# A change to a kernel

A Trainium2 kernel in raw Bass. Each change is traced through the code before it is run; then its result is given, and at the end why.

## The inputs

From the reference program:

~~~python
D_MODEL = 2048
BATCH = 1
SEQ = 256
DEPTH = 1
DEC_BATCH = 8
DEC_SEQ = 8
PAST_LEN = 2048
PAGE_SIZE = 128
C_CONV = 1024
CONV_W = 31
SW_GROUPS = 3
SW_WINDOWS = (128, 512, 2048)
SW_DILATIONS = (1, 4, 16)
SW_SPAN = 128
SW_HG = 4
SW_HD = 128
SW_OUT = SW_HG * SW_HD
SW_BLK = 128
N_MEM = 256
MEM_H = 4
MEM_HD = 256
MEM_W = MEM_H * MEM_HD
N_BRANCH = 3
IN_CONV = 2 * C_CONV
IN_SW = SW_GROUPS * 3 * SW_OUT
IN_MEMQ = MEM_W
IN_GATE = N_BRANCH * D_MODEL
IN_COLS = IN_CONV + IN_SW + IN_MEMQ + IN_GATE
PEER_HEADS = 8
PEER_NKEYS = 128
PEER_N = PEER_NKEYS * PEER_NKEYS
PEER_DKEY = 256
PEER_TOPK = 16
PEER_BLK = 128
EPS = 1e-6
kernel_name = 'hybrid_conv_dilated_mem_peer_step'
~~~

The reference program's inputs, by name, type and shape:

~~~text
x_prompt: float32 [1, 256, 2048]
x_sample: float32 [8, 8, 2048]
mem_prompt: float32 [1, 256, 2048]
state_conv: float32 [1, 8, 30, 1024]
state_sw0_k: float32 [1, 8, 128, 4, 128]
state_sw0_v: float32 [1, 8, 128, 4, 128]
state_sw1_k: float32 [1, 8, 512, 4, 128]
state_sw1_v: float32 [1, 8, 512, 4, 128]
state_sw2_k: float32 [1, 8, 2048, 4, 128]
state_sw2_v: float32 [1, 8, 2048, 4, 128]
cache_mem_k: float32 [1, 8, 256, 4, 256]
cache_mem_v: float32 [1, 8, 256, 4, 256]
norm1_g: float32 [1, 2048]
mem_norm_g: float32 [1, 2048]
w_in: float32 [1, 2048, 13824]
conv_w: float32 [1, 31, 1024]
conv_b: float32 [1, 1024]
conv_ln_g: float32 [1, 1024]
conv_ln_b: float32 [1, 1024]
w_conv_o: float32 [1, 1024, 2048]
sw_q_g: float32 [1, 3, 128]
sw_k_g: float32 [1, 3, 128]
w_sw_o: float32 [1, 512, 2048]
w_mem_k: float32 [1, 2048, 1024]
w_mem_v: float32 [1, 2048, 1024]
mem_q_g: float32 [1, 256]
mem_k_g: float32 [1, 256]
w_mem_o: float32 [1, 1024, 2048]
w_out: float32 [1, 2048, 2048]
norm2_g: float32 [1, 2048]
peer_w_q: float32 [1, 2048, 2048]
peer_k1: float32 [1, 128, 128]
peer_k2: float32 [1, 128, 128]
peer_u: float32 [1, 16384, 2048]
peer_v: float32 [1, 16384, 2048]
~~~

## The kernel

This version passes the check below. Parts that the changes do not touch are left out, as marked.

~~~python
from contextlib import ExitStack
import concourse.bass as bass
from concourse import mybir
F32 = mybir.dt.float32
F32R = mybir.dt.float32r
U32 = mybir.dt.uint32
ALU = mybir.AluOpType
ACT = mybir.ActivationFunctionType
AX = mybir.AxisListType
P = 128
D = 2048
KT = D // P
NP, NB, NS = 256, 8, 8
NT = NP + NB * NS
CC, CW = 1024, 31
CT = CC // P
G, HG = 3, 4
WINDOWS, DILATIONS = (128, 512, 2048), (1, 4, 16)
UNITS = sum(min(r, NS) for r in DILATIONS)
NM, MH, MD = 256, 4, 256
PH, PK, TOPK = 8, 128, 16
# ... lines 22 to 24 left out
OPROJ_BLOCKS, OUT_BLOCKS, WQ_BLOCKS, U_BLOCKS, V_BLOCKS = 40, 32, 32, 256, 256
# ... lines 26 to 30 left out
OUT0 = OPROJ0 + OPROJ_BLOCKS
# ... lines 32 to 72 left out
class Place:
    def __init__(self, const, *terms):
        self.const, self.terms = const, terms
    def __add__(self, k):
        return Place(self.const + k, *self.terms)
    def over(self, d):
        return Place(self.const // d, *[(per // d, reg) for per, reg in self.terms])
    def value(self, scale=1, plus=0):
        total = self.const * scale + plus
        for per, reg in self.terms:
            total = reg * (per * scale) + total
        return total
# ... lines 85 to 87 left out
def build(nc, a, o):
    ctx = ExitStack()
    with ctx:
        def sb(name, shape, dt=F32, scope=ctx):
            return scope.enter_context(nc.sbuf_tensor(name, shape, dt))
        def sem(name):
            return ctx.enter_context(nc.semaphore(name))
# ... lines 95 to 105 left out
        ones = sb("ones", [P, P])
# ... lines 107 to 112 left out
        g1, gm, g2 = param(KT), param(KT), param(KT)
# ... lines 114 to 117 left out
        x_raw = sb("x_raw", [P, KT, NT], scope=low)
        m_raw = sb("m_raw", [P, KT, NM], scope=low)
        sq4 = sb("sq4", [P, 2, 4, NT], scope=low)
        rms_m = sb("rms_m", [P, 2, NM], scope=low)
        rms_x = sb("rms_x", [P, 2, NT], scope=low)
        rms_col = sb("rms_col", [P, 2], scope=low)
        mx_hi = sb("mx_hi", [P, KT, NM], F32R, scope=low)
# ... lines 125 to 129 left out
        mk = sb("mk", [P, 2 * MH, NM], scope=high)
# ... lines 131 to 134 left out
        mx_lo = sb("mx_lo", [P, KT, NM], F32R, scope=ex)
# ... lines 136 to 169 left out
        km = over("km", 97792, [P, 2, 2 * MH * NM])
# ... lines 171 to 177 left out
        acc = over("acc", 0, [P, KT, NT])
        xs2_hi = over("xs2_hi", 20480, [P, KT, NT], F32R)
        xs2_lo = over("xs2_lo", 40960, [P, KT, NT], F32R)
        sqh = over("sqh", 61440, [P, 4, NT])
        rms_h = over("rms_h", 66560, [P, 2, NT])
        xn = over("xn", 20480, [P, KT, NT])
# ... lines 184 to 217 left out
        ps = ctx.enter_context(nc.psum_tensor("ps", [P, 8, 512], F32))
        gates_d = scratch("gates_d", [3 * KT, P, NT])
# ... lines 220 to 228 left out
        sq_done, sq_summed, rooted, normed = sem("sq_done"), sem("sq_summed"), sem("rooted"), sem("normed")
        xs_hi_done, xs_lo_done = sem("xs_hi_done"), sem("xs_lo_done")
        x_hi_half, x_lo_half = sem("x_hi_half"), sem("x_lo_half")
        dve_set = sem("dve_set")
        state_copied, conv_prev_loaded = sem("state_copied"), sem("conv_prev_loaded")
        sig_done = sem("sig_done")
# ... lines 235 to 240 stand in the diff
        vt_turned, vt_copied, new_stored, tails_copied = (
            sem("vt_turned"), sem("vt_copied"), sem("new_stored"), sem("tails_copied"))
        dist_p_loaded, dist_s_loaded = sem("dist_p_loaded"), sem("dist_s_loaded")
# ... lines 244 to 278 left out
        def tile_view(t, i, lo=0, n=NT):
            return t[:, bass.ds(i, 1), lo:lo + n].rearrange("p o n -> p (o n)")
        def strided(view, offset, dims):
            return bass.AP(view.tensor, view.offset + offset, [list(view.ap[0])] + dims)
# ... lines 283 to 298 left out
        def _(sp):
            def load(src, i, n):
                if n.const >= 4 or n.terms:
                    sp.wait_ge(lo_done, n.value(plus=-3))
                sp.dma_start(raw[:, n.const % 4, :],
                             src[bass.ds(i, 1)].rearrange("o p n -> (o p) n")).then_inc(raw_loaded[n.const % 4], 16)
            def rest_of_stage(src, base, blocks):
                with sp.Fori(1, blocks // 4) as i:
                    for r in range(4):
                        load(src, i * 4 + r, Place(base + r, (4, i)))
            def first_of_stage(src, base):
                for r in range(4):
                    load(src, r, Place(base + r))
# ... lines 312 to 347 left out
            with sp.Fori(1, OPROJ_BLOCKS // 4) as i:
                for r in range(4):
                    load(gates, i * 4 + (GATE_BLOCKS + r), Place(OPROJ0 + r, (4, i)))
            for name, base, blocks in (("w_out", OUT0, OUT_BLOCKS), ("w_q", WQ0, WQ_BLOCKS)):
# ... lines 352 to 391 left out
        def _(pool):
# ... lines 393 to 398 left out
            def keep(g, name, b, part, parts):
                batch, n = WINDOWS[g] * HG * P, (WINDOWS[g] - NS) * HG * P // parts
                at = b * batch + part * n
                src = a[f"sw{g}_{name}"].rearrange("b n -> (b n)")[bass.ds(at + NS * HG * P, n)]
                dst = o[f"sw{g}_{name}"].rearrange("b n -> (b n)")[bass.ds(at, n)]
                pool.dma_start(dst.rearrange("(c n) -> c n", c=16), src.rearrange("(c n) -> c n", c=16)
                               ).then_inc(state_copied, 16)
            def keep_state(name, tile, tiles):
                with pool.Fori(0, NB) as b:
# ... lines 408 to 410 left out
                    with pool.Fori(0, 4) as part:
# ... lines 412 to 441 left out
            for g in range(G):
                for part, name in enumerate("kv"):
                    src = new_d[part].rearrange("(b t) c -> b t c", b=NB)[:, :, g * HG * P:(g + 1) * HG * P]
                    dst = o[f"sw{g}_{name}"].rearrange("b (l c) -> b l c", c=HG * P)[:, WINDOWS[g] - NS:, :]
                    pool.dma_start(dst, src).then_inc(tails_copied, 16)
# ... lines 447 to 456 left out
            for s in gates_stored:
                pool.wait_ge(s, 16 * (3 * KT // 2))
            pool.wait_ge(osw_lo_done, 1)
            pool.dma_start(acc[:], a["xT"]).then_inc(acc_loaded, 16)
            by_tile = gates_d.rearrange("(b m) p n -> m p b n", b=3)
            for m in range(KT):
# ... lines 463 to 465 left out
            for m in range(2 * KT):
                pool.wait_ge(bank_free, taken(OUT_T + m))
                keep_piece("v", KT + m)
            pool.memset(acc_s[NB * NS:P, :], 0.0).then_inc(upper_set, 1)
            for part, table in enumerate((a["u_rows"], a["v_rows"])):
                for j in range(SLOTS):
# ... lines 472 to 476 left out
                    pool.indirect_dma_start(
                        out=rows[:, m % ROWS, :], out_offset=None, in_=table,
                        in_offset=bass.IndirectOffsetOnAxis(ap=idx[:, j:j + 1], axis=0)
# ... lines 480 to 485 left out
        def _(act):
            A = act.activation
            def split_hi(n):
                s = n.const % 4
                act.wait_ge(raw_loaded[s], n.over(4).value(16, 16))
                if n.const >= 4 or n.terms:
# ... lines 492 to 500 stand in the diff
                    last = A(mx_hi[:, k, :], m_raw[:, k, :], ACT.Identity, scale=gm[:, k:k + 1])
                last.then_inc(m_hi_done, 1)
            act.dma_start(prm[:], a["params"]).then_inc(prm_loaded, 16)
# ... lines 504 to 512 left out
            split_hi(Place(2))
            split_hi(Place(3))
            for t in range(MEMK_BLOCKS // 2):
                if t < 2:
# ... lines 517 to 523 stand in the diff
                    if t == 2:
                        act.wait_ge(x_loaded, 16)
# ... lines 526 to 532 stand in the diff
                split_hi(Place(MEMV0 + 4 + r))
                if r == 2:
                    act.wait_ge(normed, 2)
                    A(xs_hi[:, 0:8, :], x_raw[:, 0:8, :], ACT.Copy).then_inc(x_hi_half, 1)
                if r == 5:
                    A(xs_hi[:, 8:16, :], x_raw[:, 8:16, :], ACT.Copy).then_inc(xs_hi_done, 1)
            with act.Fori(0, CT // 2) as i:
                for u in range(2):
# ... lines 541 to 544 left out
                    A(sig[:], ps[:, 2 * u + 1, 0:NT], ACT.Sigmoid).then_inc(sig_done, 1)
            with act.Fori(0, 22) as i:
# ... lines 547 to 551 left out
            def gate(t, per=0, i=None):
# ... lines 553 to 557 left out
                A(gate_st[:, t % 2, :], ps[:, t % 2, 0:NT], ACT.Sigmoid).then_inc(bank_free, 1)
                if per:
                    act.wait_ge(bank_free, i * per + taken(GATE_T + t))
                    dst = gates_d[bass.ds(i * per + t, 1)].rearrange("o p n -> (o p) n")
# ... lines 562 to 567 left out
            for c in range(2):
                if c:
                    act.wait_ge(ln_summed, 2)
                A(qk_sq[:], cc[:, 4 * c:4 * c + 4, :], ACT.Square).then_inc(ln_squared, 1)
            gate(0)
            act.wait_ge(ln_summed, 3)
            A(rms_c[:, 0, :], ps[:, 3, 0:NT], ACT.Sqrt, bias=EPS, scale=1.0 / CC).then_inc(ln_rooted, 1)
            for c in range(2):
                act.wait_ge(ln_summed, 3 + c)
                A(qk_sq[:, :, 0:NM], mk[:, 4 * c:4 * c + 4, :], ACT.Square).then_inc(ln_squared, 1)
            gate(1)
            act.wait_ge(ln_summed, 5)
            A(qk_r[:, :, 0:NM].rearrange("p (b h) n -> p b h n", b=2),
              ps[:, 4:6, :].rearrange("p b (h n) -> p b h n", h=2), ACT.Sqrt, bias=EPS, scale=1.0 / MD
              ).then_inc(ln_rooted, 1)
            def squares(k):
# ... lines 584 to 590 stand in the diff
                elif k % 2:
                    scale, bias = 1.0 / P, EPS
                A(r_row[rows_of, :], ps[rows_of, 2, 0:NT], ACT.Sqrt, bias=bias, scale=scale).then_inc(rooted, 1)
            squares(0)
# ... lines 595 to 603 left out
            for ct in range(CT):
                A(cc[:, ct, :], cc[:, ct, :], ACT.Silu, bias=lnb[:, ct:ct + 1], scale=lng[:, ct:ct + 1])
            gate(11)
            act.drain()
            S0, S1 = slice(0, G * P), slice(G * P, G * (P + NP))
            def window_exp(h):
                act.wait_ge(a_biased, h + 1)
                for qb, cols in enumerate((S0, S1)):
                    e = A(sS[:, cols], sS[:, cols], ACT.Exp, bias=stat[:, qb:qb + 1], accum_out=stat[:, 2 + qb:3 + qb])
# ... lines 613 to 617 left out
            def memory_exp(h):
                act.wait_ge(m_maxed, h + 1)
                at, st = 512 * (h % 2), 8 + 8 * (h % 2)
                for qb in range(2):
                    e = A(sS[:, at + qb * NM:at + (qb + 1) * NM], ps[:, 2, qb * NM:(qb + 1) * NM], ACT.Exp,
# ... lines 623 to 627 left out
            def sample_exp(i):
                act.wait_ge(s_maxed, i + 1)
                for b in range(4):
                    bias = s_stat(i, 2)[:, b:b + 1]
                    A(near(b, 0, NP), near(b, 0, NP), ACT.Exp, bias=bias, accum_out=s_stat(i, 3)[:, b:b + 1])
                    e = A(far(b, 0, P + NEW), far(b, 0, P + NEW), ACT.Exp, bias=bias,
                          accum_out=s_stat(i, 4)[:, b:b + 1])
                e.then_inc(s_exped, 1)
            def sample_memory_exp(i):
# ... lines 637 to 639 left out
                for b in range(4):
                    e = A(sS[:, b * NM:(b + 1) * NM], ps[:, km_bank(4 * i + b), b % 2 * NM:(b % 2 + 1) * NM], ACT.Exp,
# ... lines 642 to 658 left out
            A(xs_hi[:, 0:CT, :], cc[:], ACT.Copy).then_inc(xs_hi_done, 1)
            act.wait_ge(s_kept, 2)
            A(xs_hi[:, CT:2 * CT, :], hb[:, 36:44, :], ACT.Copy).then_inc(xs_hi_done, 1)
            A(osw_hi[:], hb[:, 8:8 + HG, :], ACT.Copy).then_inc(osw_hi_done, 1)
            with act.Fori(0, 2) as i:
                n = Place(OPROJ0, (20, i))
                for m in range(KT // 2):
                    for r in range(3 if m % 2 == 0 else 2):
                        split_hi(n + ((m // 2) * 5 + (0 if m % 2 == 0 else 3) + r + 4))
                    act.wait_ge(merged, i * 8 + (m + 1))
                    A(tile_view(xs2_hi, i * 8 + m), mt[:, 3, :], ACT.Copy).then_inc(merged_hi, 1)
            with act.Fori(0, OUT_BLOCKS // 4) as i:
# ... lines 671 to 679 stand in the diff
                A(xs_hi[:, 4 * c:4 * c + 4, :], xn[:, 4 * c:4 * c + 4, :], ACT.Copy).then_inc(xs_hi_done, 1)
            def top_gates(step):
                act.wait_ge(t_picked, step + 1)
                for t in range(5):
                    e = A(ce[:, t, :], cv[:, t, :], ACT.Exp, bias=tz[:, t:t + 1], accum_out=tz[:, 5 + t:6 + t])
# ... lines 685 to 689 left out
            for w in range(KT):
# ... lines 691 to 693 left out
            def gate_hot(m):
# ... lines 695 to 697 left out
                for t in range(2, 4):
                    tok = slice(4 * m + t, 4 * m + t + 1)
                    A(hot[:, m % 2, 1, t, :], iota[:], ACT.Abs, bias=T[:, 1, tok], scale=-1.0)
                act.drain()
                for t in range(2, 4):
                    tok = slice(4 * m + t, 4 * m + t + 1)
                    last = A(hot[:, m % 2, 1, t, :], hot[:, m % 2, 1, t, :], ACT.Relu, bias=T[:, 2, tok],
# ... lines 705 to 716 left out
            def make_hi(i):
# ... lines 718 to 720 left out
                A(cf_hi[:, i % 3, :], cf[:, i % 3, :], ACT.Copy).then_inc(c_hi, 1)
            for k in range(P):
                next_hi(U0 + 2 * k + 4)
                if group_at(k) is not None:
# ... lines 725 to 729 left out
                A(gelu_st[:, slot, k % 2, :], ps[:, k % 2, 0:NP], ACT.Gelu_apprx_tanh).then_inc(bank_free, 1)
                if group_at(k - 1) is not None:
# ... lines 732 to 736 left out
                if k == DOT_U + DOT_TILES + 2:
                    act.wait_ge(row_used, SLOTS)
                    A(dots_g[:], dots[:], ACT.Gelu_apprx_tanh).then_inc(dots_gelu, 1)
# ... lines 740 to 753 left out
        def _(dve):
            TT, STT, TS = dve.tensor_tensor, dve.scalar_tensor_tensor, dve.tensor_scalar
            def move(out, src):
                return TS(out, src, 1.0, None, ALU.mult)
            def split_lo(n):
                s = n.const % 4
                dve.wait_ge(hi_done, n.value(plus=1))
                TT(w_lo[:, s, :], raw[:, s, :], w_hi[:, s, :].bitcast(F32), ALU.subtract).then_inc(lo_done, 1)
            def ended(n):
                dve.wait_ge(w_released, n.value(plus=1))
            def scale_by_norm(dst, src, gain, root, cols, first, tiles):
                for k in range(first, first + tiles):
                    last = STT(out=dst[:, k, :], in0=src[:, k, :], scalar=gain[:, k:k + 1], in1=root[:, 1, 0:cols],
# ... lines 767 to 773 left out
            dve.memset(ones[:], 1.0).then_inc(dve_set, 1)
# ... lines 775 to 777 left out
                for k in range(4 * c, 4 * c + 4):
                    last = STT(out=mx_lo[:, k, :], in0=m_raw[:, k, :], scalar=gm[:, k:k + 1],
                               in1=mx_hi[:, k, :].bitcast(F32), op0=ALU.mult, op1=ALU.subtract)
                last.then_inc(m_lo_done, 1)
# ... lines 782 to 787 stand in the diff
            split_lo(Place(1))
            memory_lo(2)
            memory_lo(3)
            split_lo(Place(2))
            split_lo(Place(3))
            for t in range(MEMK_BLOCKS // 2):
                split_lo(Place(2 * t + 4))
                if t == 2:
                    dve.wait_ge(m_root, 1)
                    dve.reciprocal(rms_m[:, 1, :], rms_m[:, 0, :]).then_inc(m_root, 1)
                    dve.drain()
                    keep_key(0)
                    keep_key(1)
                if t == 6:
                    dve.wait_ge(rooted, 2)
                    dve.reciprocal(rms_x[:, 1, :], rms_x[:, 0, :])
# ... lines 804 to 809 stand in the diff
                if t >= 2:
                    keep_key(t)
                if t == 7:
                    scale_by_norm(x_raw, x_raw, g1, rms_x, NT, 6, 10).then_inc(normed, 1)
            for r in range(MEMV_BLOCKS):
                split_lo(Place(MEMV0 + 4 + r))
                if r in (3, 6):
# ... lines 817 to 819 left out
                    TT(xs_lo[:, half, :], x_raw[:, half, :], xs_hi[:, half, :].bitcast(F32), ALU.subtract
                       ).then_inc(done, 1)
                if r % 8 == 7:
                    i = r // 8
                    ended(Place(MEMV0 + r))
                    dve.drain()
# ... lines 826 to 830 left out
            with dve.Fori(0, CT // 2) as i:
                for u in range(2):
# ... lines 833 to 836 left out
                    TT(tile_view(ue, i * 2 + u, CW - 1, NP), ps[:, 2 * u, 0:NP], sig[:, 0:NP], ALU.mult)
                    TT(ue[:, bass.ds(i * 2 + u, 1), PW:].rearrange("p o (b w) -> p (o b) w", b=NB)[:, :, CW - 1:SWD],
# ... lines 839 to 842 left out
            with dve.Fori(0, 2) as i:
                for pair in range(CT // 4):
                    def tap_view(cx, w):
                        ct = i * (CT // 2) + cx
                        sample = ue[:, bass.ds(ct, 1), PW:].rearrange("p o (b w) -> p (o b) w", b=NB)
                        return (tile_view(cc, ct, 0, NP), tile_view(ue, ct, w, NP),
                                cc[:, bass.ds(ct, 1), NP:NT].rearrange("p o (b t) -> p (o b) t", b=NB),
                                sample[:, :, w:w + NS], cw[:, bass.ds(i * (CT // 2 * CW) + (cx * CW + w), 1)])
                    for r in range(TAP_STEPS):
                        split_lo(Place(PROJ0 + 4 * CT + 4 + pair * TAP_STEPS + r, (TAP_STEPS * CT // 4, i)))
                        for w in range(r * CW // TAP_STEPS, (r + 1) * CW // TAP_STEPS):
                            dve.drain()
                            for cx in (2 * pair, 2 * pair + 1):
                                out_p, in_p, out_s, in_s, tap = tap_view(cx, w)
                                if w == 0:
                                    bias = cb[:, bass.ds(i * (CT // 2) + cx, 1)]
                                    TS(out_p, in_p, tap, bias, ALU.mult, ALU.add)
                                    last = TS(out_s, in_s, tap, bias, ALU.mult, ALU.add)
                                else:
                                    STT(out=out_p, in0=in_p, scalar=tap, in1=out_p, op0=ALU.mult, op1=ALU.add)
                                    last = STT(out=out_s, in0=in_s, scalar=tap, in1=out_s, op0=ALU.mult, op1=ALU.add)
# ... lines 864 to 870 left out
            dve.drain()
# ... lines 872 to 874 left out
            STT(out=cc[:], in0=strided(ps[:, 2, :], 0, [[0, CT], [1, NT]]), scalar=-1.0 / CC, in1=cc[:],
                op0=ALU.mult, op1=ALU.add).then_inc(ln_centered, 1)
# ... lines 877 to 879 left out
            dve.drain()
            TT(cc[:], cc[:], strided(rms_c[:, 1, :], 0, [[0, CT], [1, NT]]), ALU.mult).then_inc(ln_scaled, 1)
            gate(1)
            dve.wait_ge(ln_rooted, 2)
            dve.reciprocal(qk_r[:, :, 0:NM], qk_r[:, :, 0:NM])
            dve.drain()
            for h in range(MH):
                for half in range(2):
                    t = mk[:, 2 * h + half, :]
                    last = STT(out=t, in0=t, scalar=mkg[:, half:half + 1], in1=qk_r[:, h, 0:NM],
# ... lines 890 to 915 left out
            for g in range(G):
                for f in range(4):
                    m = 4 * g + f
                    dve.wait_ge(vt_turned, m + 1)
                    if f < 2:
                        dst = vnp[:, f, g * HG:(g + 1) * HG, :].rearrange("p h d -> p (h d)")
                        src = ps[:, 2 + f, :]
                    else:
                        dst = nnew[:, f - 2, g * HG * P:(g + 1) * HG * P]
                        src = ps[0:NB * NS, 2 + f, :]
                    dve.tensor_copy(dst, src).then_inc(vt_copied, 1)
            gate(11)
            def negmax(out, src):
                return dve.tensor_reduce(out, src, AX.X, ALU.max, negate=True)
            def window_softmax(h):
                dve.wait_ge(a_scored, h + 1)
                for g in range(G):
# ... lines 933 to 935 left out
                    src = ps[:, 3 + g // 2, (g % 2) * NP:(g % 2 + 1) * NP]
                    STT(out=sS[:, G * P + g * NP:G * P + (g + 1) * NP], in0=dpr[:, 1, g, :], scalar=m, in1=src,
                        op0=ALU.mult, op1=ALU.add)
                dve.drain()
# ... lines 940 to 943 left out
                dve.drain()
# ... lines 945 to 950 left out
            def memory_softmax(h):
# ... lines 952 to 956 left out
                dve.drain()
# ... lines 958 to 986 left out
            def sample_max(i):
                dve.wait_ge(kv_used, KV_SLOTS + 4 * UNITS * (i + 1))
                scores = ps[:, 5, :]
                TT(four(near(0, 0, NP), NP), strided(scores, 0, [[6 * P, 2], [3 * P, 2], [1, NP]]),
                   strided(dsm[:, 0:NP], 0, [[0, 2], [0, 2], [1, NP]]), ALU.add)
                TT(four(far(0, 0, P), P), strided(scores, NP, [[6 * P, 2], [3 * P, 2], [1, P]]),
                   strided(dsm[:, NP:G * P], 0, [[0, 2], [0, 2], [1, P]]), ALU.add)
                dve.tensor_copy(four(far(0, P, P + NEW), NEW),
                                strided(pTs[i][:, :, :, :, :], 0, [[8 * HG * NS, 2], [4 * HG * NS, 2], [1, NEW]]))
                dve.drain()
                negmax(s_stat(i, 0).rearrange("p (a b) -> p a b", a=2), four(near(0, 0, NP), NP))
                negmax(s_stat(i, 1).rearrange("p (a b) -> p a b", a=2), four(far(0, 0, P + NEW), P + NEW))
                dve.drain()
                TT(s_stat(i, 2), s_stat(i, 0), s_stat(i, 1), ALU.min).then_inc(s_maxed, 1)
# ... lines 1001 to 1005 left out
            def sample_out(i):
                TT(s_stat(i, 5), s_stat(i, 3), s_stat(i, 4), ALU.add)
                dve.drain()
                dve.reciprocal(s_stat(i, 6), s_stat(i, 5))
                dve.drain()
# ... lines 1011 to 1033 left out
            def sample_memory_out(i):
                dve.reciprocal(n_stat(i, 2), n_stat(i, 1))
                dve.drain()
# ... lines 1037 to 1043 left out
            def sample_memory_keep(i):
                dve.wait_ge(n_back, i + 1)
                for c in range(2):
                    cols = slice(NP + 32 * i + 16 * c, NP + 32 * i + 16 * (c + 1))
                    for dt in range(2):
                        move(hb[:, 36 + dt:43 + dt:2, cols].rearrange("p h (b t) -> p b h t", b=2),
# ... lines 1050 to 1052 left out
            dve.drain()
# ... lines 1054 to 1086 left out
            TT(xs_lo[:, 0:CT, :], cc[:], xs_hi[:, 0:CT, :].bitcast(F32), ALU.subtract).then_inc(xs_lo_done, 1)
            dve.wait_ge(xs_hi_done, 4)
            TT(xs_lo[:, CT:2 * CT, :], hb[:, 36:44, :], xs_hi[:, CT:2 * CT, :].bitcast(F32), ALU.subtract
               ).then_inc(xs_lo_done, 1)
            dve.wait_ge(osw_hi_done, 1)
            TT(osw_lo[:], hb[:, 8:8 + HG, :], osw_hi[:].bitcast(F32), ALU.subtract).then_inc(osw_lo_done, 1)
            with dve.Fori(0, 2) as i:
                n = Place(OPROJ0, (20, i))
                for m in range(KT // 2):
# ... lines 1096 to 1101 left out
                    TT(mt[:, 0, :], gl[:, u, 0, :], ps[:, 2 + 3 * u, 0:NT], ALU.mult)
                    TT(mt[:, 1, :], gl[:, u, 1, :], ps[:, 4 + 3 * u, 0:NT], ALU.mult)
                    TT(mt[:, 2, :], gl[:, u, 2, :], ps[:, 3 + 3 * u, 0:NT], ALU.mult).then_inc(o_taken, 1)
                    dve.drain()
                    TT(mt[:, 0, :], mt[:, 0, :], mt[:, 1, :], ALU.add)
                    dve.drain()
                    TT(mt[:, 3, :], mt[:, 0, :], mt[:, 2, :], ALU.add).then_inc(merged, 1)
                    dve.wait_ge(merged_hi, i * 8 + (m + 1))
                    TT(tile_view(xs2_lo, i * 8 + m), mt[:, 3, :], tile_view(xs2_hi, i * 8 + m).bitcast(F32),
                       ALU.subtract).then_inc(merged_lo, 1)
            def add_tiles(n, m):
                split_lo(n + 4)
                split_lo(n + 5)
                ended(n + 1)
# ... lines 1116 to 1124 stand in the diff
            for c in range(4):
                scale_by_norm(xn, acc, g2, rms_h, NT, 4 * c, 4).then_inc(normed, 1)
            for c in range(4):
                part = slice(4 * c, 4 * c + 4)
                dve.wait_ge(xs_hi_done, 5 + c)
                TT(xs_lo[:, part, :], xn[:, part, :], xs_hi[:, part, :].bitcast(F32), ALU.subtract
# ... lines 1131 to 1149 left out
            def select(step):
                bank = 5 if step % 2 else 2
                scores = [ps[:, bank + n // 4, (n % 4) * PK:(n % 4 + 1) * PK] for n in range(10)]
# ... lines 1153 to 1158 left out
                dve.drain()
# ... lines 1160 to 1166 left out
                dve.drain()
# ... lines 1168 to 1171 left out
                dve.drain()
# ... lines 1173 to 1176 left out
                TT(tS[:].rearrange("p t (a b) -> p t a b", a=TOPK),
                   strided(tv[:, :, :], 0, [[2 * TOPK, 5], [1, TOPK], [0, TOPK]]),
                   strided(tv[:, :, :], TOPK, [[2 * TOPK, 5], [0, TOPK], [1, TOPK]]), ALU.add)
                dot_between(step)
                dve.drain()
# ... lines 1182 to 1186 left out
                dve.drain()
# ... lines 1188 to 1194 left out
                dve.drain()
# ... lines 1196 to 1200 left out
                dve.drain()
                for t in range(5):
                    dve.max_index(ci[:, t, 8:16], cv[:, t, 8:16], tW[:, wide[t]])
                dve.drain()
# ... lines 1205 to 1207 left out
                dve.drain()
                dve.tensor_copy(cabf[:], cab[:])
                dve.drain()
                for half in range(2):
                    TT(eq[:], strided(iota16[:, :], 0, [[0, 5], [0, TOPK], [1, TOPK]]),
                       strided(cabf[:, :, :, :], half * 5 * TOPK, [[TOPK, 5], [1, TOPK], [0, TOPK]]), ALU.is_equal)
                    next_lo()
                    dve.drain()
                    TT(eq[:], eq[:], strided(tif[:, :, :], half * TOPK, [[2 * TOPK, 5], [0, TOPK], [1, TOPK]]),
                       ALU.mult)
                    dot_between(step)
                    dve.drain()
                    dve.tensor_reduce(R[:, half, :, step, :], eq[:], AX.X, ALU.add)
                    next_lo()
                    dve.drain()
                part = slice(step * TOPK, (step + 1) * TOPK)
                STT(out=idxf[:, part], in0=R[:, 0, 4, step, :], scalar=float(PK), in1=R[:, 1, 4, step, :],
                    op0=ALU.mult, op1=ALU.add)
                dve.wait_ge(t_exped, step + 1)
                dve.reciprocal(tz[:, 10:15], tz[:, 5:10])
                dve.drain()
                dve.tensor_copy(idx[:, part], idxf[:, part]).then_inc(idx_set, 1)
                TT(R[:, 2, :, step, :], ce[:], strided(tz[:, :], 10, [[1, 5], [0, TOPK]]), ALU.mult
# ... lines 1231 to 1253 left out
            def set_tokens():
# ... lines 1255 to 1258 left out
                dve.drain()
                TS(minus_g[:], T[:, 2, :], -1.0, None, ALU.mult).then_inc(t_set, 1)
            def set_hot(m):
                dve.wait_ge(hot_used, m + 1)
                TT(hot[:, m % 2, 0], strided(iota[:, :], 0, [[0, 4], [1, PK]]),
# ... lines 1264 to 1268 left out
            def make_c(i):
# ... lines 1270 to 1272 left out
                TT(cf[:, i % 3, :].rearrange("p (b t) -> p b t", t=32),
                   actc[:, c, i % CHUNK, :].rearrange("p (b t) -> p b t", t=32), gc[:, c, :, i % CHUNK, :], ALU.mult
                   ).then_inc(c_made, 1)
            def make_lo(i):
# ... lines 1277 to 1279 left out
                TT(cf_lo[:, i % 3, :], cf[:, i % 3, :], cf_hi[:, i % 3, :].bitcast(F32), ALU.subtract).then_inc(c_lo, 1)
            for k in range(first_u, P):
# ... lines 1282 to 1286 left out
                if group_at(k) is not None:
# ... lines 1288 to 1295 left out
            TT(coef[:], R[:, 2, 4, :, :].rearrange("p s k -> p (s k)"), dots_g[:], ALU.mult)
            dve.wait_ge(upper_set, 1)
            for i in range(P):
# ... lines 1299 to 1303 left out
                for j in due(i, ACC_V, ACC_TILES, 0, SLOTS):
                    m = SLOTS + j
                    dve.wait_ge(row_loaded[m % ROWS], 16 * (m // ROWS + 1))
                    dve.drain()
                    last = STT(out=acc_s[:], in0=rows[:, m % ROWS, :], scalar=coef[:, j:j + 1], in1=acc_s[:],
                               op0=ALU.mult, op1=ALU.add)
                    last.then_inc(row_used, 1)
                    if j == SLOTS - 1:
                        dve.drain().then_inc(sample_done, 1)
                if i == P - 2:
                    dve.wait_ge(upper_moved, 16)
                    TT(acc_s[0:NB * NS, :], acc_s[0:NB * NS, :], y_up[:], ALU.add).then_inc(sample_done, 1)
# ... lines 1316 to 1319 left out
        def _(pe):
# ... lines 1321 to 1324 left out
            def stream(n, out, hi, lo, first, start, stop, cols=NT, tiles=8, at=0):
                s = n.const % 4
                for k in range(tiles):
                    w = slice((at + k) * P, (at + k + 1) * P)
                    last = three(out, w_hi[:, s, w], w_lo[:, s, w], hi[:, first + k, 0:cols], lo[:, first + k, 0:cols],
# ... lines 1330 to 1333 left out
            def project(n, tile, bank, hi, lo, cols=NT, second_half=None):
                pe.wait_ge(bank_free, tile.value(plus=1))
                for half in range(2):
                    split_done(n + half)
                    if half and second_half:
                        pe.wait_ge(*second_half)
                    stream(n + half, ps[:, bank, 0:cols], hi, lo, 8 * half, half == 0, half == 1, cols
                           ).then_inc(w_released, 1)
            pe.sem_inc(kv_used, KV_SLOTS)
# ... lines 1343 to 1352 stand in the diff
                    pe.wait_ge(bank_free, t - 1)
                for half in range(2):
                    n = Place(MEMK0 + 2 * t + half)
                    split_done(n)
                    if t == 0:
# ... lines 1358 to 1375 stand in the diff
                    n = Place(MEMV0 + r, (8, i))
                    split_done(n)
                    for kk in range(2):
                        k, w = 2 * r + kk, slice(kk * 512, (kk + 1) * 512)
                        for tt in range(2):
                            t = slice(tt * P, (tt + 1) * P)
                            last = three(ps[:, tt, :], mx_hi[:, k, t], mx_lo[:, k, t], w_hi[:, r % 4, w],
                                         w_lo[:, r % 4, w], k == 0, k == KT - 1)
# ... lines 1384 to 1386 left out
            with pe.Fori(0, CT // 2) as i:
# ... lines 1388 to 1390 left out
            with pe.Fori(0, PROJ_BLOCKS // 4 - CT) as i:
# ... lines 1392 to 1397 left out
            for ct in range(CT):
                last = pe.matmul(ps[:, 2, 0:NT], ones[:], cc[:, ct, :], start=ct == 0, stop=ct == CT - 1)
            last.then_inc(ln_summed, 1)
            gate(0)
            for c in range(2):
                pe.wait_ge(ln_squared, c + 1)
                for k in range(4):
                    last = pe.matmul(ps[:, 3, 0:NT], ones[:], qk_sq[:, k, :],
# ... lines 1406 to 1408 left out
            for c in range(2):
                pe.wait_ge(ln_squared, 2 + c + 1)
                for h in range(2):
                    for half in range(2):
                        last = pe.matmul(ps[:, 4 + c, h * NM:(h + 1) * NM], ones[:], qk_sq[:, 2 * h + half, 0:NM],
                                         start=half == 0, stop=half == 1)
                last.then_inc(ln_summed, 1)
            def row_sums(k):
                pe.wait_ge(sq_done, 8 + k + 1)
                for t in range(HG):
# ... lines 1419 to 1421 left out
                    last = pe.matmul(ps[32 * head:32 * head + 32, 2, 0:NT], ones[:, 0:32], qk_sq[:, t, :],
                                     start=first, stop=final, tile_position=(0, 32 * head))
                last.then_inc(sq_summed, 1)
# ... lines 1425 to 1437 left out
            for g in range(G):
                for f in range(4):
# ... lines 1440 to 1442 left out
                    for h in range(HG):
                        tile = g * 12 + (4 if f == 2 else 8) + h
                        cols = slice(f * P, (f + 1) * P) if f < 2 else slice(NP, NT)
                        rows = cols.stop - cols.start
                        last = pe.transpose(ps[0:rows, 2 + f, h * P:(h + 1) * P], hb[:, tile, cols], ident[:])
# ... lines 1448 to 1495 left out
            def sample_turn(i):
                pe.wait_ge(s_exped, i + 1)
                for b in range(4):
                    if b == 3:
                        pe.wait_ge(pt_copied, 4 * i + 1)
                    bank = 5 + b % 3
# ... lines 1502 to 1504 left out
                    pe.transpose(ps[0:NEW, bank, 3 * P:4 * P], far(b, P, P + NEW), ident[:]).then_inc(s_turned, 1)
# ... lines 1506 to 1518 left out
            def window_turn(h):
# ... lines 1520 to 1522 left out
                for c in range(2 * G):
                    src = sS[:, (G + c) * P:(G + c + 1) * P]
                    last = pe.transpose(ps[:, 3 + c // 3, (c % 3) * P:(c % 3 + 1) * P], src, ident[:])
# ... lines 1526 to 1535 left out
            def memory_scores(h):
# ... lines 1537 to 1541 left out
                for qb in range(2):
                    for half in range(2):
                        last = pe.matmul(ps[:, 2, qb * NM:(qb + 1) * NM], hb[:, 36 + 2 * h + half, qb * P:(qb + 1) * P],
                                         km[:, 0, (2 * h + half) * NM:(2 * h + half + 1) * NM],
                                         start=half == 0, stop=half == 1)
                last.then_inc(m_scored, 1)
            def memory_turn(h):
# ... lines 1549 to 1552 left out
                for qb in range(2):
                    for st in range(2):
                        src = sS[:, at + qb * NM + st * P:at + qb * NM + (st + 1) * P]
                        last = pe.transpose(ps[:, 3, st * NP + qb * P:st * NP + (qb + 1) * P], src, ident[:])
# ... lines 1557 to 1568 left out
            def sample_memory(n):
# ... lines 1570 to 1576 left out
                cols = slice(b % 2 * NM, (b % 2 + 1) * NM)
                for half in range(2):
                    for h in range(MH):
                        at = (2 * h + half) * NM if n < NB else half * MH * MD + h * MD
                        mine = hb[:, 36 + 2 * h + half, own(b)] if n < NB else pm[:, b, half, h, :]
                        last = pe.matmul(ps[32 * h:32 * h + NS, km_bank(b), cols], mine, km[:, n % 2, at:at + NM],
                                         start=half == 0, stop=half == 1, tile_position=(0, 32 * h))
                last.then_inc(km_used, 1)
            def sample_memory_turn(i):
                pe.wait_ge(n_exped, i + 1)
                for b in range(4):
                    for st in range(2):
                        at = b % 2 * NM + st * P
                        last = pe.transpose(ps[:, km_bank(4 * i + b), at:at + P],
                                            sS[:, b * NM + st * P:b * NM + (st + 1) * P], ident[:])
# ... lines 1592 to 1627 left out
            pe.wait_ge(bank_free, taken(GATE_T + 3 * KT - 1))
            pe.wait_ge(xs_lo_done, 3)
            with pe.Fori(0, 2) as i:
                for pair in range(KT // 4):
# ... lines 1632 to 1645 left out
                                pe.wait_ge(xs_lo_done, 4)
                            stream(n + r, ps[:, 2 + 3 * u + branch, 0:NT], xs_hi, xs_lo, 8 * branch, True, True
                                   ).then_inc(w_released, 1)
# ... lines 1649 to 1669 stand in the diff
            last.then_inc(h_turned, 1)
            def turn_sample():
                pe.wait_ge(h_kept, 1)
                for k in range(KT):
# ... lines 1674 to 1678 left out
            def score(step):
# ... lines 1680 to 1683 left out
                bank = 5 if step % 2 else 2
                for t in range(5):
                    for half, keys in enumerate((k1T, k2T)):
                        n = 2 * t + half
                        cols = slice(n % 4 * PK, (n % 4 + 1) * PK)
                        if t < 4:
                            last = pe.matmul(ps[:, bank + n // 4, cols],
                                             q[:, 4 * step + 2 * (t % 2) + half, t // 2 * P:(t // 2 + 1) * P], keys,
                                             start=True, stop=True)
                        else:
                            for c in range(2):
                                rows_of = slice(c * NB * NS, (c + 1) * NB * NS)
                                last = pe.matmul(ps[rows_of, bank + n // 4, cols],
# ... lines 1697 to 1700 left out
            for w in range(KT):
# ... lines 1702 to 1725 left out
            for k in range(P):
# ... lines 1727 to 1733 left out
                if group_at(k - 1) is not None:
                    spread(group_at(k - 1))
            pe.wait_ge(g_spread, GROUPS + 2)
            for bank in (2, 3, 4, 5, 6, 7, 0, 1):
                if bank == 0:
                    pe.wait_ge(bank_free, taken(V_T - 2))
                if bank == 1:
                    pe.wait_ge(bank_free, taken(V_T - 1))
                r, t, u = bank // 4, bank // 2 % 2, bank % 2
                for c in range(4):
                    pe.matmul(ps[:, bank, c * P:(c + 1) * P], acc[:, 8 * r + 4 * u + c, t * P:(t + 1) * P], ident[:],
# ... lines 1745 to 1759 left out
def _lay_out(inp):
# ... lines 1761 to 1781 left out
    conv_o = inp["w_conv_o"][0].reshape(8, P, KT, P).transpose(2, 1, 0, 3).reshape(KT, P, BLK)
    mem_o = inp["w_mem_o"][0].reshape(8, P, KT, P).transpose(2, 1, 0, 3).reshape(KT, P, BLK)
    sw_o = inp["w_sw_o"][0].reshape(4, P, KT // 2, 2, P).transpose(2, 1, 3, 0, 4).reshape(KT // 2, P, BLK)
# ... lines 1785 to 1863 left out
~~~

## The check

Each version is built for the chip and then run in the instruction-level simulator with its race detector on. The run must end, and the outputs must be finite and agree with the reference within bounds. A version can fail by a data race, a semaphore race, a deadlock, NaN or inf, wrong values, a read of memory that it has not written, or a refusal by the build. The simulator fills memory that was never written with NaN and refuses most reads of bytes that still belong to an earlier tile.

## Change 1, to the kernel above

~~~diff
--- before.py
+++ after.py
@@ -235,6 +235,7 @@
         gates_stored = [sem("gates_stored0"), sem("gates_stored1")]
         conv_done, ln_summed, ln_centered = sem("conv_done"), sem("ln_summed"), sem("ln_centered")
         ln_squared, ln_rooted, ln_scaled = sem("ln_squared"), sem("ln_rooted"), sem("ln_scaled")
+        sq_added, sqh_done, sqh_added = sem("sq_added"), sem("sqh_done"), sem("sqh_added")
         mk_ready, row_ready, row_spread = sem("mk_ready"), sem("row_ready"), sem("row_spread")
         conv_stored, mem_stored, kp_stored, vp_stored = (
             sem("conv_stored"), sem("mem_stored"), sem("kp_stored"), sem("vp_stored"))
@@ -492,9 +493,11 @@
                     act.wait_ge(w_released, n.value(plus=-3))
                 A(w_hi[:, s, :], raw[:, s, :], ACT.Copy).then_inc(hi_done, 1)
             def square(n, src, cols):
-                if n >= 2:
-                    act.wait_ge(sq_summed, n - 1)
-                A(sq4[:, n % 2, :, 0:cols], src[:, n % 4 * 4:n % 4 * 4 + 4, :], ACT.Square).then_inc(sq_done, 1)
+                if n == 4:
+                    act.wait_ge(sq_summed, 1)
+                elif n % 4 >= 2:
+                    act.wait_ge(sq_added, n - 1 - n // 4)
+                A(sq4[:, min(n % 4, 1), :, 0:cols], src[:, n % 4 * 4:n % 4 * 4 + 4, :], ACT.Square).then_inc(sq_done, 1)
             def memory_hi(c):
                 act.wait_ge(m_loaded[c], 16)
                 for k in range(4 * c, 4 * c + 4):
@@ -517,7 +520,7 @@
                     square(2 * t, m_raw, NM)
                     square(2 * t + 1, m_raw, NM)
                 if t == 2:
-                    act.wait_ge(sq_summed, 4)
+                    act.wait_ge(sq_summed, 1)
                     A(rms_m[:, 0, :], ps[:, 2, 0:NM], ACT.Sqrt, bias=EPS, scale=1.0 / D).then_inc(m_root, 1)
                 split_hi(Place(2 * t + 4))
                 if t in (2, 4):
@@ -526,7 +529,7 @@
                     square(t + 2, x_raw, NT)
                     square(t + 3, x_raw, NT)
                 if t == 6:
-                    act.wait_ge(sq_summed, 8)
+                    act.wait_ge(sq_summed, 2)
                     A(rms_x[:, 0, :], ps[:, 3, 0:NT], ACT.Sqrt, bias=EPS, scale=1.0 / D).then_inc(rooted, 2)
                 split_hi(Place(2 * t + 5))
             for r in range(MEMV_BLOCKS):
@@ -584,7 +587,7 @@
                 first = (k // 2) * 12 + (k % 2) * HG if k < 2 * G else 36 + (k - 2 * G) * HG
                 A(qk_sq[:], hb[:, first:first + HG, :], ACT.Square).then_inc(sq_done, 1)
             def root(k):
-                act.wait_ge(sq_summed, 8 + k + 1)
+                act.wait_ge(sq_summed, 2 + k + 1)
                 rows_of, scale, bias = (slice(0, P), 1.0, P * EPS)
                 if k >= 2 * G:
                     rows_of, bias = slice(0, P // 2), MD * EPS
@@ -671,9 +674,9 @@
                 for r in range(4):
                     split_hi(Place(OUT0 + 4 + r, (4, i)))
                 act.wait_ge(bank_free, i * 2 + taken(OUT_T + 1))
-                act.wait_ge(sq_summed, i + 16)
-                A(sqh[:, 0:2, :], acc[:, bass.ds(i * 2, 2), :], ACT.Square).then_inc(sq_done, 1)
-            act.wait_ge(sq_summed, 24)
+                act.wait_ge(sqh_added, i + 1)
+                A(sqh[:, 2:4, :], acc[:, bass.ds(i * 2, 2), :], ACT.Square).then_inc(sqh_done, 1)
+            act.wait_ge(sq_summed, 2 + 2 * G + 2 + 1)
             A(rms_h[:, 0, :], ps[:, 2, 0:NT], ACT.Sqrt, bias=EPS, scale=1.0 / D).then_inc(rooted, 1)
             for c in range(4):
                 act.wait_ge(normed, 11 + c)
@@ -782,6 +785,10 @@
             def keep_key(t):
                 ended(Place(MEMK0 + 2 * t + 1))
                 TT(mk[:, t, :], ps[:, (0, 1, 6, 7)[t % 4], 0:NM], rms_m[:, 1, :], ALU.mult).then_inc(bank_free, 1)
+            def add_squares(n, cols):
+                dve.wait_ge(sq_done, n + 1)
+                dve.drain()
+                TT(sq4[:, 0, :, 0:cols], sq4[:, 0, :, 0:cols], sq4[:, 1, :, 0:cols], ALU.add).then_inc(sq_added, 1)
             memory_lo(0)
             split_lo(Place(0))
             memory_lo(1)
@@ -804,6 +811,14 @@
                     dve.drain()
                     scale_by_norm(x_raw, x_raw, g1, rms_x, NT, 0, 6)
                 split_lo(Place(2 * t + 5))
+                if t < 2:
+                    if t:
+                        add_squares(2, NM)
+                    add_squares(2 * t + 1, NM)
+                if t in (2, 4):
+                    if t == 4:
+                        add_squares(6, NT)
+                    add_squares(t + 3, NT)
                 if t == 3:
                     dve.wait_ge(r_turned_m, 1)
                     dve.tensor_copy(rms_col[:], strided(ps[:, 5, :], 0, [[P, 2]]))
@@ -1116,9 +1131,14 @@
                 t = tile_view(acc, m)
                 TT(t, t, ps[:, (n.const // 2) % 2, 0:NT], ALU.add).then_inc(bank_free, 1)
             dve.wait_ge(acc_loaded, 16)
-            with dve.Fori(0, OUT_BLOCKS // 4) as i:
-                for j in range(2):
-                    add_tiles(Place(OUT0 + 2 * j, (4, i)), i * 2 + j)
+            dve.memset(sqh[:, 0:2, :], 0.0).then_inc(sqh_added, 1)
+            for j in range(2):
+                add_tiles(Place(OUT0 + 2 * j), j)
+            with dve.Fori(1, OUT_BLOCKS // 4) as i:
+                add_tiles(Place(OUT0, (4, i)), i * 2)
+                dve.wait_ge(sqh_done, i)
+                TT(sqh[:, 0:2, :], sqh[:, 0:2, :], sqh[:, 2:4, :], ALU.add).then_inc(sqh_added, 1)
+                add_tiles(Place(OUT0 + 2, (4, i)), i * 2 + 1)
             dve.wait_ge(rooted, 11)
             dve.reciprocal(rms_h[:, 1, :], rms_h[:, 0, :])
             dve.drain()
@@ -1343,10 +1363,9 @@
             pe.sem_inc(hot_used, 2)
             pe.wait_ge(dve_set, 1)
             def sum_squares(n, bank, cols):
-                pe.wait_ge(sq_done, n + 1)
+                pe.wait_ge(sq_added, 3 * n + 3)
                 for k in range(4):
-                    last = pe.matmul(ps[:, bank, 0:cols], ones[:], sq4[:, n % 2, k, 0:cols],
-                                     start=n % 4 == 0 and k == 0, stop=n % 4 == 3 and k == 3)
+                    last = pe.matmul(ps[:, bank, 0:cols], ones[:], sq4[:, 0, k, 0:cols], start=k == 0, stop=k == 3)
                 last.then_inc(sq_summed, 1)
             for t in range(MEMK_BLOCKS // 2):
                 if t >= 4:
@@ -1358,18 +1377,16 @@
                         pe.wait_ge(m_lo_done, 2 * half + 2)
                     stream(n, ps[:, (0, 1, 6, 7)[t % 4], 0:NM], mx_hi, mx_lo, 8 * half, half == 0, half == 1, NM
                            ).then_inc(w_released, 1)
-                if t < 2:
-                    sum_squares(2 * t, 2, NM)
-                    sum_squares(2 * t + 1, 2, NM)
+                if t == 1:
+                    sum_squares(0, 2, NM)
                 if t == 2:
                     pe.wait_ge(m_root, 2)
                     pe.wait_ge(const_loaded, 16 * 4)
                     for tt in range(2):
                         last = pe.transpose(ps[:, 5, tt * P:(tt + 1) * P], rms_m[:, 1, tt * P:(tt + 1) * P], ident[:])
                     last.then_inc(r_turned_m, 1)
-                if t in (3, 5):
-                    sum_squares(t + 1, 3, NT)
-                    sum_squares(t + 2, 3, NT)
+                if t == 5:
+                    sum_squares(1, 3, NT)
             with pe.Fori(0, 2) as i:
                 pe.wait_ge(bank_free, i * 2 + (MEMV_T + 2))
                 for r in range(8):
@@ -1649,21 +1666,17 @@
             pe.wait_ge(merged_lo, KT // 2)
             def out_tile(i, j):
                 project(Place(OUT0 + 2 * j, (4, i)), Place(OUT_T + j, (2, i)), j, xs2_hi, xs2_lo)
-            def pair_sums(p, i=None):
-                pe.wait_ge(sq_done, p + 17 if i is None else i + (p + 17))
-                for k in range(2):
-                    last = pe.matmul(ps[:, 2, 0:NT], ones[:], sqh[:, k, :], start=i is None and p == 0 and k == 0,
-                                     stop=p == KT // 2 - 1 and k == 1)
-                last.then_inc(sq_summed, 1)
             for t in range(4):
                 project(Place(OUT0 + 2 * t), Place(OUT_T + t), t % 2, xs2_hi, xs2_lo, second_half=(merged_lo, KT))
-                if t == 2:
-                    pair_sums(0)
             with pe.Fori(2, KT // 2) as i:
                 out_tile(i, 0)
-                pair_sums(-1, i)
                 out_tile(i, 1)
-            pair_sums(KT // 2 - 1)
+            pe.wait_ge(sqh_added, KT // 2)
+            for k in range(4):
+                if k == 2:
+                    pe.wait_ge(sqh_done, KT // 2)
+                last = pe.matmul(ps[:, 2, 0:NT], ones[:], sqh[:, k, :], start=k == 0, stop=k == 3)
+            last.then_inc(sq_summed, 1)
             pe.wait_ge(bank_free, taken(OUT_T + KT - 1))
             for k in range(KT):
                 last = pe.transpose(ps[0:NB * NS, 4 + k // 4, k % 4 * P:(k % 4 + 1) * P], acc[:, k, NP:NT], ident[:])
~~~

### Trace

1. The hunks, in order.
 - Semaphores: `sq_added`, `sqh_done` and `sqh_added` are created.
 - ACT `square(n)`: slot becomes `min(n % 4, 1)` of `sq4`. The wait becomes `sq_summed >= 1` for n=4, and `sq_added >= n - 1 - n // 4` for n%4 in {2,3}.
 - ACT memory root: waits `sq_summed >= 1` (was 4), reading bank 2. ACT x root: waits 2 (was 8), reading bank 3.
 - ACT `root(k)`: waits `2 + k + 1`.
 - ACT output stage: squares go to `sqh[:, 2:4]`, with waits on `sqh_added` and increments of `sqh_done`. The last root waits `sq_summed >= 11` when G=3.
 - DVE: `add_squares` is added, called at the end of trips t=0, 1, 2, 4 of the key loop.
 - DVE output stage: a memset of `sqh[:, 0:2]`, the first trip peeled, and an add in each later trip.
 - PE `sum_squares`: one group per input, waiting `sq_added >= 3n + 3`, called at t=1 and t=5.
 - PE output stage: `pair_sums` is replaced by one four-matmul group in bank 2 after the loop.

2. Slots and `sq_added` values. Squares 0 to 7 write slots 0,1,1,1,0,1,1,1. The DVE adds come as n = 1, 2, 3, 5, 6, 7, giving `sq_added` = 1 to 6. Square 2 waits 1 (add 1), square 3 waits 2 (add 2), square 6 waits 4 (add 5), and square 7 waits 5 (add 6). PE waits 3 and 6. Every wait names the add that frees slot 1, so the numbers match the data.

3. Are the buffers race free under these waits? Square 4 overwrites slot 0 after `sq_summed >= 1`, which follows the PE read. Square 5 follows square 4 on ACT, and that PE read itself waited for `sq_added >= 3`, so add 3 had read slot 1. `add_squares` reads slot 0 written by the previous add on the same engine. The Trainium skill's VectorE page warns that a plain start-to-start gap does not make such a read safe; here `dve.drain()` stands between, explicitly waiting for the engine to go idle. The memory question closes on that line. The operands are SBUF float32 on VectorE, with both inputs starting at partition 0, so no quadrant mismatch arises.

4. Can the engines reach those waits in this order? ACT's order from the printed context: `split_hi(Place(2))`, `split_hi(Place(3))`, then for each t: `if t < 2:` `square(2 * t, ...)`, `square(2 * t + 1, ...)`, then `split_hi(Place(2 * t + 4))`, later `split_hi(Place(2 * t + 5))`. DVE's order for each t: `split_lo(Place(2 * t + 4))`, `split_lo(Place(2 * t + 5))`, then the adds.

5. Trip t=0. ACT runs squares 0 and 1 without a wait. Then `split_hi(4)` waits `w_released >= 1` and `split_hi(5)` waits `w_released >= 2`. PE streams blocks 0 and 1 from splits already ordered ahead of the loop. `hi_done` reaches 6. DVE runs `split_lo(4)` (needs 5) and `split_lo(5)` (needs 6), then add 1 with `sq_done >= 2`. `sq_added` = 1. No cycle in this trip.

6. Trip t=1. ACT runs square 2, since `sq_added >= 1` holds; `sq_done` = 3. ACT then comes to square 3, whose wait is 3 - 1 - 0 = 2: `act.wait_ge(sq_added, n - 1 - n // 4)`. The second increment is `add_squares(2, NM)`, under `if t:` on DVE.
 DVE at t=1 begins with `split_lo(Place(6))`: `dve.wait_ge(hi_done, n.value(plus=1))` asks for 7. `hi_done` is 6. The seventh increment is the `ACT.Copy` of `split_hi(Place(6))`, which stands after square 3 on ACT. So ACT waits for DVE's add 2, DVE's add 2 stands behind `split_lo(6)` and `split_lo(7)`, and `split_lo(6)` waits for ACT's `split_hi(6)`.

7. Could an unseen part break the cycle? `sq_added` is created by this diff, and its only increment is the TT in `add_squares`; left-out lines are unchanged and cannot name it. `hi_done` counts blocks: `split_lo(n)` waits n+1, and six splits (0 to 5) precede square 3, so 7 cannot be there early without breaking the lo split of block 6. Could DVE pass its stalled wait? The Trainium skill gives each engine its own instruction stream, and lists VectorE and ScalarE queues as strict FIFO; a wait holds what stands behind it. PE does not help: at t=1 it can stream blocks 2 and 3, then stops at `sum_squares(0, ...)` for `sq_added >= 3`. The before-version had square 3 wait for `sq_summed >= 2`, produced by PE at t=0, so it had no such dependence on DVE's splits. The cycle stands, independent of timing.

8. The x half has the same shape. At t=4 ACT runs `split_hi(12)`, square 6 (needs 4, given by add 5 at t=2), then square 7 (needs 5, add 6), and only then `split_hi(13)`. DVE reaches add 6 after `split_lo(13)`, which needs `hi_done >= 14`, the increment of `split_hi(13)`. A second cycle would lie here, though the first is met earlier.

9. Output stage. DVE's memset gives `sqh_added` = 1. ACT trip i=0 waits 1, squares into `sqh[:, 2:4]`, `sqh_done` = 1. DVE trip 1 handles tile 2, waits `sqh_done >= 1`, adds, `sqh_added` = 2. Its splits before that wait need ACT's `split_hi` of trip 1, which follow trip 0's square on ACT, so nothing circles. ACT trip 1 waits 2; the last is trip 7 with `sqh_added >= 8` and `sqh_done` = 8. PE waits 8 and 8: halves 0:2 hold pairs 0 to 6 and 2:4 holds pair 7. The sum is complete.

10. Renumbered `sq_summed`. Two early sums, then eight `row_sums` give 10, and the last group gives 11; `2 + 2 * G + 2 + 1` is 11. `root(0)` waits 3. `rooted` is unchanged. These counts agree.

11. Weighing. Buffers, counts and operands hold up, and no race precedes the stall. At t=1 of the key loop, ACT's square 3 and DVE's `split_lo(6)` wait on each other on every schedule. The forecast is a deadlock there, before any output is produced; the t=4 cycle is a second instance.

Verdict before the run: it deadlocks (chance of passing: 3 in 100).

### Result

The version deadlocked.

~~~text
DeadlockException: Deadlock detected!
simulate(): machine quiescent with 43 timeline(s) still parked — deadlock:
  core 0 I-13179: parked on SemWait { wait: SyncWait { sync_type: semaphore, id: 139, ant_name: Some("sq_added"), wait_mode: sem_ge_imm, wait_value: Some(3), wait_reg: None }, receive_overhead_ns: 29 }
  core 0 I-1694: parked on SemWait { wait: SyncWait { sync_type: semaphore, id: 117, ant_name: Some("w_released"), wait_mode: sem_ge_imm, wait_value: Some(32), wait_reg: None }, receive_overhead_ns: 8 }
  core 0 I-2479: parked on SemWait { wait: SyncWait { sync_type: semaphore, id: 139, ant_name: Some("sq_added"), wait_mode: se
~~~

## Trying a fix

Steps 6 and 8 found both cycles. `sq_added` >= 3 is PE's wait in `sum_squares(0, 2, NM)`; `w_released` >= 32 is a later waiter, likely downstream; the second `sq_added` entry is cut. Adds 2 and 6 must precede the splits whose hi copies stand behind squares 3 and 7.

~~~diff
--- before.py
+++ after.py
@@ -799,5 +799,9 @@
             split_lo(Place(3))
             for t in range(MEMK_BLOCKS // 2):
+                if t == 1:
+                    add_squares(2, NM)
                 split_lo(Place(2 * t + 4))
+                if t == 4:
+                    add_squares(6, NT)
                 if t == 2:
                     dve.wait_ge(m_root, 1)
@@ -813,10 +817,6 @@
                 split_lo(Place(2 * t + 5))
                 if t < 2:
-                    if t:
-                        add_squares(2, NM)
                     add_squares(2 * t + 1, NM)
                 if t in (2, 4):
-                    if t == 4:
-                        add_squares(6, NT)
                     add_squares(t + 3, NT)
                 if t == 3:
~~~

Add 2 now needs only square 2, which add 1 admits; square 3 and `split_hi(Place(6))` follow. Add 6 stands after `split_lo(Place(12))`, whose hi copy precedes square 6, and before `split_lo(Place(13))`. Add order and all counts stay the same. The remaining risk is a fault the stall hid: the output stage's early memset of `sqh`, whose bytes may be shared with a left-out tile, or a left-out wait on an old `sq_summed` count. Both look unlikely. Chance of passing: 88 in 100.

The patched version passed the check.

The run confirms that the stall is gone and that the output stage and the renumbered counts pass behind it; the patched version was not run on a chip. The patch cures the fault and keeps the whole change. It adds no order that square 3 and square 7 do not already impose. The t=4 hunk was not tested alone. Moving squares 3 and 7 behind ACT's later splits was not tried. Calling the `w_released` waiter downstream guessed at left-out lines.

## Why change 1 failed

A wait must not stand, on its own engine, ahead of work that the other engine needs before it can post the awaited increment. The Trainium skill's pages on the architecture and TensorE give each engine its own instruction stream and strict FIFO queues to ScalarE and VectorE. Before the change, PE's sums freed the slots. They stood behind DVE's splits of earlier blocks only, whose hi copies did not stand behind the waiting squares. The waits would hang a chip likewise (not run).

The trace in hindsight. Step 6 decided it, with the right cause and counts. Step 8's second cycle stands in the failing code, but the run stopped earlier and did not show it; the patched version moves add 6 ahead of `split_lo(13)` and lacks that cycle. Steps 9 and 10 covered the output stage and the renumbered `sq_summed`; the repair leaves those lines alone and passes in the simulator. Step 6 takes its count of 6 partly from `split_hi` calls for blocks 0 and 1 in left-out lines; step 7 argued that count from the block numbering.

To carry over. When work moves to another engine and a new wait is put on it, list both engines' issue orders per trip. Check that no wait ahead of the new increment on its engine needs, directly or through a further engine, an instruction that stands behind the new wait.
